# A change to a kernel

A Trainium2 kernel in raw Bass. Each change is traced through the code before it is run; then its result is given, and at the end why.

## The inputs

From the reference program:

~~~python
D_MODEL = 1024
BATCH = 1
SEQ = 1024
DEPTH = 1
HEAD_DIM = 64
FOX_HEADS = 8
FOX_WIDTH = FOX_HEADS * HEAD_DIM
MLSTM_HEADS = 8
MLSTM_QK_DIM = 32
MLSTM_V_DIM = 64
MLSTM_QK_WIDTH = MLSTM_HEADS * MLSTM_QK_DIM
MLSTM_V_WIDTH = MLSTM_HEADS * MLSTM_V_DIM
MIX_WIDTH = FOX_WIDTH + MLSTM_V_WIDTH
CONV_WIDTH = 4
FOX_BLOCK = 128
MLSTM_CHUNK = 64
SPLIT_WIDTHS = (FOX_WIDTH, FOX_WIDTH, FOX_WIDTH, FOX_HEADS,
                MLSTM_QK_WIDTH, MLSTM_QK_WIDTH, MLSTM_V_WIDTH,
                MLSTM_HEADS, MLSTM_HEADS, MLSTM_V_WIDTH)
IN_PROJ_WIDTH = sum(SPLIT_WIDTHS)
N_EXPERTS = 32
TOP_K = 4
D_EXPERT = D_MODEL
SWIGLU_ALPHA = 1.702
SWIGLU_LIMIT = 7.0
MOE_BLOCK = 128
NORM_EPS = 1e-5
kernel_name = "hymba_fox_mlstm_moe_layer"
_drawn_inputs = setup_inputs
def setup_inputs(seed: int = 0) -> dict:
    key = jax.random.key(seed)
    ks = jax.random.split(key, 20)
    n = jax.random.normal
    L = DEPTH
    return {
        "x": n(ks[0], (BATCH, SEQ, D_MODEL), jnp.float32),
        "attn_norm_w": 1.0 + 0.02 * n(ks[1], (L, D_MODEL), jnp.float32),
        "w_in": n(ks[2], (L, D_MODEL, IN_PROJ_WIDTH), jnp.float32) * D_MODEL ** -0.5,
        "fox_f_bias": 3.0 + 0.5 * n(ks[3], (L, FOX_HEADS), jnp.float32),
        "fox_q_norm_w": 1.0 + 0.02 * n(ks[4], (L, HEAD_DIM), jnp.float32),
        "fox_k_norm_w": 1.0 + 0.02 * n(ks[5], (L, HEAD_DIM), jnp.float32),
        "fox_out_norm_w": 1.0 + 0.02 * n(ks[6], (L, FOX_WIDTH), jnp.float32),
        "mlstm_conv_w": 0.5 * n(ks[7], (L, CONV_WIDTH, 2 * MLSTM_QK_WIDTH), jnp.float32),
        "mlstm_i_bias": 0.1 * n(ks[8], (L, MLSTM_HEADS), jnp.float32),
        "mlstm_f_bias": 3.0 + 0.5 * n(ks[9], (L, MLSTM_HEADS), jnp.float32),
        "mlstm_out_norm_w": 1.0 + 0.02 * n(ks[10], (L, MLSTM_V_WIDTH), jnp.float32),
        "w_out": n(ks[11], (L, MIX_WIDTH, D_MODEL), jnp.float32) * MIX_WIDTH ** -0.5,
        "moe_norm_w": 1.0 + 0.02 * n(ks[12], (L, D_MODEL), jnp.float32),
        "router_w": n(ks[13], (L, D_MODEL, N_EXPERTS), jnp.float32) * D_MODEL ** -0.5,
        "router_b": 0.01 * n(ks[14], (L, N_EXPERTS), jnp.float32),
        "expert_w_gate_up": n(ks[15], (L, N_EXPERTS, D_MODEL, 2 * D_EXPERT), jnp.float32) * D_MODEL ** -0.5,
        "expert_b_gate_up": 0.01 * n(ks[16], (L, N_EXPERTS, 2 * D_EXPERT), jnp.float32),
        "expert_w_down": n(ks[17], (L, N_EXPERTS, D_EXPERT, D_MODEL), jnp.float32) * D_EXPERT ** -0.5,
        "expert_b_down": 0.01 * n(ks[18], (L, N_EXPERTS, D_MODEL), jnp.float32),
    }
def setup_inputs(seed=0):
    import zlib
    import numpy as np
    out = dict(_drawn_inputs(seed))
    spreads = {}
    factors = {'mlstm_i_bias': 8.0, 'expert_b_gate_up': 8.0, 'expert_b_down': 8.0}
    for name, (base, spread) in spreads.items():
        noise = np.random.default_rng([zlib.crc32(name.encode()), seed]).standard_normal(out[name].shape)
        drawn = base * np.exp(spread * noise) if base else spread * noise
        out[name] = __import__('jax').numpy.asarray(drawn.astype(out[name].dtype))
    for name, factor in factors.items():
        out[name] = (out[name] * factor).astype(out[name].dtype)
    return out
~~~

## The kernel

This version passes the check below. Parts that the changes do not touch are left out, as marked.

~~~python
import math
import concourse.bass as bass
from concourse import mybir
P = 128
D = 1024
S = 1024
TT = S // P
KT = D // P
H = 8
HD = 64
QK = 32
AUG = HD + 2
# ... lines 13 to 31 left out
def layer_kernel(nc, A, out):
# ... lines 33 to 70 left out
    before = ext.take("before", [P, P])
# ... lines 72 to 111 left out
    CROW, MROW, STK = HD, HD + 2, HD + 2 + 2 * H
# ... lines 113 to 162 left out
    def tok(t):
        return slice(t * P, (t + 1) * P)
# ... lines 165 to 227 left out
    def stage12():
# ... lines 229 to 261 left out
        with nc.Block() as block:
            @block.sync
            def _(sp):
# ... lines 265 to 322 left out
                def raw_rows(j):
# ... lines 324 to 337 left out
                    if j == 4:
                        sp.wait_ge(s_out, OUT_OF["v", 3] + 1)
                        sp.dma_start(KA[CROW:CROW + 2, :, 0:CH].bitcast(f32), dC[:, :, 0:CH]).then_inc(s_kaug, 16)
# ... lines 341 to 894 left out
    QA = r3x.take("QA", [P, 2, H, CH], f32r)
# ... lines 896 to 933 left out
    TURNS = [("prep", t, i) for t in range(2) for i in (2, 3)]
    for t_ in range(4):
        if t_ + 2 <= 4:
            TURNS.extend(("prep", t_ + 2, i) for i in (2, 3))
# ... lines 938 to 940 left out
    for u_ in range(NU):
        if prepared_after(u_):
            TURNS.append(("prep", *prepared_after(u_)))
# ... lines 944 to 948 left out
    TURN_OF = {x: n for n, x in enumerate(TURNS)}
# ... lines 950 to 1008 left out
    rank = r5.take("rank", [P, TT, NE])
    braw = Region(A_X + 60 * KB, 4 * KB).take("braw", [P, 2 * CH])
    sel = Region(A_TR, 4 * KB).take("sel", [P, TT * TOPK, NE])
    r5w = Region(A_X + 64 * KB, 8 * KB)
    oneR = r5w.take("oneR", [P, 2, TOPK, UN])
    tokR = r5w.take("tokR", [P, 2, TOPK, UN], f32r)
    oneU = r5w.take("oneU", [P, 2, TOPK, NUM], f32r)
    prod = Region(A_X + 120 * KB, 4 * KB).take("prod", [P, TT * TOPK, NE])
    G = Region(A_CONST + 2 * P * 4, KB).take("G", [P, TT, NE])
    MAGIC = 12582912.0
    w_gu = A["expert_w_gate_up"][0].rearrange("e (k p) n -> e p k n", p=P)
    w_dn = A["expert_w_down"][0].rearrange("e (k p) n -> e p k n", p=P)
    b_gu, b_dn = A["expert_b_gate_up"][0], A["expert_b_down"][0]
    r6 = Region(A_X, 128 * KB)
    VH = r6.take("VH", [P, 3, KT, CH], f32r)
    A2 = r6.take("A2", [P, KT, 2 * NW], f32r)
    T2 = r6.take("T2", [P, KT, 2 * NW], f32r)
    VL = r6.take("VL", [P, 3, KT, CH], f32r)
    lo2 = r6.take("lo2", [P, CH])
    zz = r6.take("zz", [P, 2, NW])
    u1 = r6.take("u1", [P, CH])
    qa = r6.take("qa", [P, CH])
    r6e = Region(ext.at, 16 * KB)
    yb = r6e.take("yb", [P, 2, CH])
    yl = r6e.take("yl", [P, 2, CH])
    xg = r6e.take("xg", [P, 2, D])
    btT = Region(ext.at + 16 * KB, 2 * KB).take("btT", [P, 2, 2 * GU, NE])
    r6f = Region(ext.at + 16 * KB + 2304, nc.sbuf_usable_end - ext.at - 16 * KB - 2304)
    btab = r6f.take("btab", [P, 2 * CH], f32r)
    hot_e = Region(A_CONST, KB).take("hot_e", [P, 2, P], f32r)
    r6t = Region(A_TR, 4 * KB)
    sg = r6t.take("sg", [P, GU * NW])
    icur = r6f.take("icur", [P, 3], u32)
    bcur = r6f.take("bcur", [P, 2, 2 * GU])
    ecur = r6f.take("ecur", [P, 1])
    warm = r6f.take("warm", [P, 1])
    wbT = r6f.take("wbT", [P, KT])
    HK = KT // 2
    TOP = ALPHA * LIMIT / (1.0 + math.exp(-ALPHA * LIMIT))
    s_raw = [[nc.alloc_semaphore(f"s6_raw{i}{hf}") for hf in range(2)] for i in range(3)]
    s_hi, s_w = nc.alloc_semaphore("s6_hi"), nc.alloc_semaphore("s6_w")
    s_ic, s_xg = nc.alloc_semaphore("s6_ic"), [nc.alloc_semaphore(f"s6_xg{h}") for h in range(2)]
    def load_half(sp, c, e, hf):
        for g in range(2):
            ks = slice(hf * HK + 2 * g, hf * HK + 2 * g + 2)
            if c < GU:
                at = (c % 2) * D + (c // 2) * CH
                src = w_gu[bass.ds(e, 1), :, ks, at:at + CH]
            else:
                src = w_dn[bass.ds(e, 1), :, ks, (c - GU) * CH:(c - GU + 1) * CH]
            sp.dma_start(RAW[:, c % 3, ks], src.rearrange("a p k n -> p (a k) n")).then_inc(s_raw[c % 3][hf], 16)
    def load(sp, c, e):
        load_half(sp, c, e, 0)
        load_half(sp, c, e, 1)
    def bias_of(c):
        return b_gu[:, (c % 2) * D + (c // 2) * CH:(c % 2) * D + (c // 2 + 1) * CH]
    def bias_rows(rows, j):
        return rows[:, j * CH:(j + 1) * CH]
    def split_hi(act, i, hf):
        ks = slice(hf * HK, (hf + 1) * HK)
        act.activation(VH[:, i, ks], RAW[:, i, ks], ACT.Copy).then_inc(s_hi, 1)
    def split_lo(dve, i, hf, rounded):
        dve.wait_ge(s_hi, rounded)
        ks = slice(hf * HK, (hf + 1) * HK)
        dve.tensor_tensor(VL[:, i, ks], RAW[:, i, ks], VH[:, i, ks].bitcast(f32), ALU.subtract).then_inc(s_w, 1)
    def height(h):
        return P if h == 0 else UN
    def gather(pool):
        for h in range(2):
            m = height(h)
            pool.indirect_dma_start(xg[0:m, h], None, dH2, bass.IndirectOffsetOnAxis(ap=icur[0:m, 2 * h:2 * h + 1], axis=0)).then_inc(s_xg[h], 16)
    def stage3():
# ... lines 1081 to 1087 stand in the diff
        s_whi = s3("whi")
        s_oe, s_o, s_sq, s_fsum, s_mix = s3("oe"), s3("o"), s3("sq"), s3("fsum"), s3("mix")
        def s4(n):
            return sem("s4_" + n)
        held.extend([*s_wr[0], *s_wr[1]])
        s_wb, s_rw, s_x, s_st = s4("wb"), s4("rw"), [s4("x0"), s4("x1")], [s4("st0"), s4("st1")]
        s_sh = [s4("sh0"), s4("sh1")]
        s_whi1, s_wlo, s_pr, s_x1, s_ss, s_rs, s_h2, s_rT, s_h2T, s_l, s_lg = (s4(n) for n in ("hi", "w", "product", "x1d", "ss", "rs", "h2", "T", "h2T", "l", "lg"))
        s_M, s_mhi, s_mlo, s_rww = s4("M"), s4("mhi"), s4("mlo"), s4("rww")
        def s5(n):
            return sem("s5_" + n)
        s_it, s_on, s_sel, s_rank, s_one_r, s_tok_r, s_one_u, s_list, s_e = (s5(n) for n in ("iota", "ones", "sel", "rank", "one_r", "tok_r", "one_u", "list", "exp"))
        s_m, s_tab, s_tb, s_ix, s_ixz = s5("m"), s5("tabs"), s5("tab_rows"), s5("idx"), s5("idx_zero")
        s_braw, s_diag, s_exp, s_bt, s_bT, s_btT = s5("braw"), s5("diag"), s5("expert"), s5("btable"), s5("bturned"), s5("btT")
        s_gate = s5("gates")
        HT = TT // 2
        s_wlo0 = s4("w0")
        with nc.Block() as block:
            @block.sync
            def _(sp):
                def tile(t):
                    for i, src in ((1, dQ), (0, dK)):
                        if i == 0 and t < EARLY:
                            continue
                        if i == 0 and t == EARLY:
                            sp.wait_ge(s_vt, TT)
                        if t >= 5:
                            sp.wait_ge(s_T, TURN_OF["prep", t - 2, 2 * i + 1 if t >= EARLY + 2 else 3] + 1)
                        sp.dma_start(qks[t % 2][:, i].rearrange("p h a d -> p (h a d)"), src[tok(t), :]).then_inc(s_ld[i][t % 2], 16)
                tile(3)
                tile(4)
                sp.dma_start(KA[CROW:CROW + 2, :, CH:S].bitcast(f32), dC[:, :, CH:S]).then_inc(s_aug, 16)
                sp.wait_ge(s_hots, 1)
                for h in range(H):
                    sp.dma_start(KA[MROW:STK, h].bitcast(f32).rearrange("p (r c) -> p r c", c=P), bc(hots[MROW:STK, h].unsqueeze(1), [2 * H, TT, P])).then_inc(s_aug, 16)
                for t in range(TT):
                    if t >= 4:
                        sp.wait_ge(s_vt, t - 3)
                    sp.dma_start(vin(t), dV[tok(t), :]).then_inc(s_vl[t % 4], 16)
                sp.dma_start(fw[:], A["fox_out_norm_w"][0].partition_broadcast(P)).then_inc(s_fw, 16)
                for t in range(5, TT):
                    tile(t)
                for b in range(S * TOPK // P, SLOTS // P):
                    if b == S * TOPK // P:
                        sp.wait_ge(s_zero, 1)
                    sp.dma_start(dY[b * P:(b + 1) * P, :].rearrange("p (a c) -> p a c", a=4), bc(zeros[:].unsqueeze(1), [P, 4, 2 * P])).then_inc(s_filled, 16)
                sp.wait_ge(s_S, UNIT_OF[1, H // 2, 0])
                load_out_weights(sp)
                sp.wait_ge(s_filled, 16 * (SLOTS // P - S * TOPK // P))
                sp.wait_ge(s_vt, TT)
                sp.wait_ge(s_T, TURN_OF["prep", TT - 1, 3] + 1)
                sp.dma_start(wb4[:], A["moe_norm_w"][0].partition_broadcast(P)).then_inc(s_wb, 16)
                sp.dma_start(xr[:, 0], x2[tok(0), :]).then_inc(s_x[0], 16)
                sp.wait_ge(s_pv, NU)
                sp.wait_ge(s_T, TURN_OF["out", NHEAD - 1] + 1)
                sp.dma_start(rw[:], A["router_w"][0].rearrange("(k p) e -> p k e", p=P)).then_inc(s_rw, 16)
                sp.dma_start(wbT[:], A["moe_norm_w"][0].rearrange("(k p) -> p k", p=P), allow_slow_non_contiguous=True).then_inc(s_rw, 16)
                sp.dma_start(rb[:], A["router_b"][0].partition_broadcast(P)).then_inc(s_rw, 16)
                for t in range(TT + 1):
                    if 1 <= t < TT:
                        if t >= 2:
                            sp.wait_ge(s_x1, 2 * (t - 1))
                        sp.dma_start(xr[:, t % 2], x2[tok(t), :]).then_inc(s_x[t % 2], 16)
                    if t == 0:
                        for g in range(4):
                            for j in range(2):
                                sp.dma_start(bias_rows(braw[32 * g:32 * g + NE], j), bias_of(j + 2 * (g // 2))).then_inc(s_braw, 16)
                    if t == TT - 1:
                        sp.wait_ge(s_M, TT)
                        load(sp, 0, 0)
                        load(sp, 1, 0)
                    if t >= 1:
                        sp.wait_ge(s_x1, 2 * t)
                        sp.dma_start(dX1[tok(t - 1), :], x1[:, (t - 1) % 2]).then_inc(s_st[(t - 1) % 2], 16)
                        sp.wait_ge(s_h2, t)
                        sp.dma_start(dH2[tok(t - 1), :], h2[:, (t - 1) % 2]).then_inc(s_sh[(t - 1) % 2], 16)
                sp.wait_ge(s_l, TT)
                load(sp, 2, 0)
                for i in range(2):
                    sp.wait_ge(s_st[i], 16 * HT)
                    sp.wait_ge(s_sh[i], 16 * HT)
            @block.gpsimd
            def _(pool):
                link = chain(pool, "s3_pool")
                pool.tensor_copy(causR[:], causal[:])
                pool.tensor_copy(identR[:], ident[:]).then_inc(s_const, 1)
                link(pool.memset(hots[:], 0.0))
                for at in (MROW, MROW + H):
                    link(pool.affine_select(out=hots[:], in_=hots[:], compare_op=ALU.not_equal, fill=1.0,
# ... lines 1177 to 1182 stand in the diff
                    pool.wait_ge(s_ta, BY_ACT["prep", t, g] + 1)
                    pool.tensor_copy(KA[0:HD, 4 * g:4 * g + 4, tok(t)], KB_[0:HD, 4 * g:4 * g + 4, tok(t)]).then_inc(s_ka, 1)
                def head(n):
                    return MIX[:, 4 * (n // H):4 * (n // H) + 4, (n % H) * HD:(n % H + 1) * HD]
                def squares(n):
                    pool.wait_ge(s_o, n + 1)
                    if n >= 2:
                        pool.wait_ge(s_fsum, n - 1)
                    pool.tensor_tensor(sq4[:, n % 2], head(n), head(n), ALU.mult).then_inc(s_sq, 1)
                def finish(n):
                    if n == 0:
                        pool.wait_ge(s_fw, 16)
                    pool.wait_ge(s_fsum, n + 1)
                    link(inv_root(pool, link, fsum[:, n % 2], fsum[:, n % 2], HD))
                    link(pool.tensor_tensor(head(n), head(n), bc(fsum[:, n % 2].unsqueeze(2), [P, 4, HD]), ALU.mult))
                    pool.tensor_tensor(head(n), head(n), bc(fw[:, (n % H) * HD:(n % H + 1) * HD].unsqueeze(1), [P, 4, HD]), ALU.mult).then_inc(s_mix, 1)
                def values_in(t):
                    pool.wait_ge(s_vl[t % 4], 16 * (t // 4 + 1))
                    pool.tensor_copy(VT[:, t, :, 0:HD], vin(t).rearrange("p (h d) -> p h d", h=H)).then_inc(s_vt, 1)
                for t in range(TT):
                    values_in(t)
                for u in range(NU):
                    x = prepared_after(u)
                    if x and x[1] < 2:
                        keys(*x)
                    n = turned_after(u)
                    if n is not None:
                        squares(n)
                        if n >= 1:
                            finish(n - 1)
                finish(NHEAD - 2)
                squares(NHEAD - 1)
                finish(NHEAD - 1)
                pool.wait_ge(s_pv, NU)
                pool.wait_ge(s_S, NU)
                pool.wait_ge(s_T, TURN_OF["out", NHEAD - 1] + 1)
                pool.iota(iotaE[:], pattern=[[1, NE]], base=0, channel_multiplier=0, allow_small_or_imprecise_dtypes=True)
                pool.iota(iotaR[:], pattern=[[1, UN]], base=0, channel_multiplier=0, allow_small_or_imprecise_dtypes=True)
                pool.iota(iotaU[:], pattern=[[1, NUM]], base=0, channel_multiplier=0, allow_small_or_imprecise_dtypes=True)
                pool.iota(srow[:], pattern=[[1, 1]], base=0, channel_multiplier=1, allow_small_or_imprecise_dtypes=True)
                pool.iota(tokid[:], pattern=[[P, TT]], base=0, channel_multiplier=1, allow_small_or_imprecise_dtypes=True).then_inc(s_it, 1)
                pool.tensor_copy(onesR[:], ones[:])
                pool.tensor_copy(beforeR[:], before[:]).then_inc(s_on, 1)
                pool.memset(idxall[:], 0).then_inc(s_ixz, 1)
                pool.wait_ge(s_wb, 16)
                for t in range(TT):
                    pool.wait_ge(s_ss, t + 1)
                    r = rmsB[:, t:t + 1]
                    link(inv_root(pool, link, r, r, D))
                    pool.sem_inc(s_rs, 1)
                    if t >= 2:
                        pool.wait_ge(s_sh[t % 2], 16 * (t // 2))
                    link(pool.tensor_scalar(h2[:, t % 2], x1[:, t % 2], r, None, ALU.mult))
                    pool.tensor_tensor(h2[:, t % 2], h2[:, t % 2], wb4[:], ALU.mult).then_inc(s_h2, 1)
                for i in range(2):
                    pool.wait_ge(s_st[i], 16 * HT)
                    pool.wait_ge(s_sh[i], 16 * HT)
                pool.wait_ge(s_sel, TT)
                pool.tensor_tensor(g4[:], m8[:, :, 0:TOPK], bc(m8[:, :, 0:1], [P, TT, TOPK]), ALU.subtract).then_inc(s_m, 1)
                pool.wait_ge(s_ix, 2)
                pool.tensor_copy(icur[:], idxall[:, 0:3]).then_inc(s_ic, 1)
                pool.wait_ge(s_ic, 1)
                gather(pool)
                pool.wait_ge(s_gate, 1)
                link(pool.tensor_tensor(prod[:], sel[:], bc(g4[:].rearrange("p t k -> p (t k)").unsqueeze(2), [P, TT * TOPK, NE]), ALU.mult))
                by_pick = prod[:].rearrange("p (t k) e -> p t k e", k=TOPK)
                link(pool.tensor_tensor(G[:], by_pick[:, :, 0], by_pick[:, :, 1], ALU.add))
                for k in range(2, TOPK):
                    link(pool.tensor_tensor(G[:], G[:], by_pick[:, :, k], ALU.add))
            @block.scalar
            def _(act):
                def prepared(t, i):
                    n = TURN_OF["prep", t, i]
                    act.wait_ge(s_T, n + 1)
# ... lines 1257 to 1262 left out
                    if t < 4:
                        ins = act.activation(QA[0:HD, t // 4, 4 * g:4 * g + 4, tok(t % 4)], src[HD:P], ACT.Copy)
                    ins.then_inc(s_ta, 1)
                def rows(t):
                    n = TURN_OF["rows", t]
                    act.wait_ge(s_T, n + 1)
                    act.activation(QA[CROW:STK, t // 4, :, tok(t % 4)], bc(ps[6 + n % 2][CROW:STK, 0:P].unsqueeze(1), [STK - CROW, H, P]), ACT.Copy).then_inc(s_ta, 1)
# ... lines 1270 to 1276 left out
                def out_of(n):
                    act.wait_ge(s_pv, [u for u in LASTS if LASTS[u] == n][0] + 1)
                    if n >= 2:
                        act.wait_ge(s_T, TURN_OF["out", n - 2] + 1)
# ... lines 1281 to 1325 left out
                    act.activation(sqr4[:], x1[:, t % 2], ACT.Square, accum_out=rmsB[:, t:t + 1]).then_inc(s_ss, 1)
                for t in range(TT):
                    if t + 1 < TT:
                        mixed_hi(t + 1)
                    if t >= 1:
                        turned_out(t - 1, 0)
                        turned_out(t - 1, 1)
                    if t == 2:
                        act.wait_ge(s_bt, 1)
                        act.wait_ge(s_mix, NHEAD)
                        act.wait_ge(s_filled, 16 * (SLOTS // P - S * TOPK // P))
                        act.activation(btab[:], braw[:], ACT.Copy).then_inc(s_bt, 1)
                    if t == TT - 1:
                        for hf in range(2):
                            act.wait_ge(s_raw[0][hf], 32)
                            split_hi(act, 0, hf)
                        turned_out(t, 0)
                    squares_of(t)
                turned_out(TT - 1, 1)
                def split_first(c, hf):
                    act.wait_ge(s_raw[c][hf], 32)
                    split_hi(act, c, hf)
                act.wait_ge(s_pr, 2 * TT)
                split_first(1, 0)
                act.wait_ge(s_bT, 1)
                act.wait_ge(s_sel, TT)
                for q in range(2):
                    act.activation(btT[:, :, 4 * q:4 * q + 4], ps[q][:, 0:8 * NE].rearrange("p (g i e) -> p g i e", g=2, i=4), ACT.Copy).then_inc(s_btT, 1)
                split_first(1, 1)
                for t in range(TT):
                    act.wait_ge(s_one_r, t + 1)
                    if t >= 2:
                        act.wait_ge(s_list, t - 1)
                    act.activation(tokR[:, t % 2], oneR[:, t % 2], ACT.Copy, scale=tokid[:, t:t + 1]).then_inc(s_tok_r, 1)
                act.wait_ge(s_ixz, 1)
                act.wait_ge(s_list, TT)
                act.activation(idxall[0:UN, 0:SBMAX + 2], ps[7][0:UN, 0:SBMAX + 2], ACT.Copy).then_inc(s_ix, 1)
                act.activation(idxall[UN:P, 0:SBMAX + 2], ps[7][0:UN, 1:SBMAX + 3], ACT.Copy).then_inc(s_ix, 1)
                act.wait_ge(s_m, 1)
                act.activation(g4[:], g4[:], ACT.Exp).then_inc(s_e, 1)
                split_first(2, 0)
                split_first(2, 1)
            @block.vector
            def _(dve):
                link = chain(dve, "s3_dve")
                def queries(t, i):
                    g = i % 2
                    dve.wait_ge(s_ta, BY_ACT["prep", t, i] + 1)
                    dve.tensor_copy(QA[0:HD, t // 4, 4 * g:4 * g + 4, tok(t % 4)], QB[HD:P, t // 4, 4 * g:4 * g + 4, tok(t % 4)]).then_inc(s_qa, 1)
                def biggest(t, h):
                    v = t * H + h
                    dve.wait_ge(s_mx, v + 1)
                    if t >= 2 and h == 0:
                        dve.wait_ge(s_mcol, t - 1)
                    s_in = ps[v % 2][:, 0:(t + 1) * P] if t < 4 else pair(0, (t + 1) * P)
                    dve.tensor_reduce(nmax[:, t % 2, h:h + 1], s_in, X, ALU.max, negate=True).then_inc(s_nmax, 1)
                    if h == H - 1:
                        dve.wait_ge(s_nmax, v + 1)
                        if t >= 2:
                            dve.wait_ge(s_T, TURN_OF["rows", t - 2] + 1)
                        m = mcol[:, t % 2, MROW:MROW + H]
                        link(dve.tensor_copy(m, nmax[:, t % 2]))
                        dve.tensor_tensor(mcol[:, t % 2, MROW + H:STK], nmax[:, t % 2], m.bitcast(f32), ALU.subtract).then_inc(s_mcol, 1)
                def outputs(n):
                    k = TURN_OF["out", n]
                    dve.wait_ge(s_T, k + 1)
                    b = ps[6 + k % 2][:, 0:4 * VA].rearrange("p (t c) -> p t c", t=4)
                    link(dve.reciprocal(rl[:, n % 2], b[:, :, HD]))
                    dve.tensor_tensor(MIX[:, 4 * (n // H):4 * (n // H) + 4, (n % H) * HD:(n % H + 1) * HD], b[:, :, 0:HD],
                                      bc(rl[:, n % 2].unsqueeze(2), [P, 4, HD]), ALU.mult).then_inc(s_o, 1)
                def sums(n):
                    dve.wait_ge(s_sq, n + 1)
# ... lines 1398 to 1412 stand in the diff
                    x = prepared_after(u)
                    if x and x[1] >= 2:
                        queries(*x)
                    n = turned_after(u)
                    if n is not None:
                        outputs(n)
                    if turned_after(u - 2) is not None:
                        sums(turned_after(u - 2))
                    q = split_after(u)
                    if q is not None:
                        dve.wait_ge(s_whi, q + 1)
                        dve.tensor_tensor(WL[:, 0, 2 * q:2 * q + 2], WRAW[0][:, 2 * q:2 * q + 2], WH[:, 0, 2 * q:2 * q + 2].bitcast(f32), ALU.subtract).then_inc(s_wlo0, 1)
                def mixed_lo(t):
                    dve.wait_ge(s_mhi, t + 1)
                    dve.tensor_tensor(XT[:, t % 2, 1].rearrange("p k c -> p (k c)"), pair(1 if t == 0 else 3, D), XT[:, t % 2, 0].bitcast(f32).rearrange("p k c -> p (k c)"), ALU.subtract).then_inc(s_mlo, 1)
                def route(t):
                    dve.wait_ge(s_l, t + 1)
                    dve.wait_ge(s_rs, t + 1)
                    dve.scalar_tensor_tensor(out=logits[:, t], in0=ps[4][:, 0:NE], scalar=rmsB[:, t:t + 1], in1=rb[:], op0=ALU.mult, op1=ALU.add).then_inc(s_lg, 1)
                    dve.wait_ge(s_lg, t + 1)
                    link(dve.max(m8[:, t], logits[:, t]))
                    link(dve.max_index(ix8[:, t], m8[:, t], logits[:, t]))
                    ks = slice(t * TOPK, (t + 1) * TOPK)
                    link(dve.tensor_copy(ixf[:, ks], ix8[:, t, 0:TOPK]))
                    link(dve.tensor_tensor(sel[:, ks], bc(iotaE[:].unsqueeze(1), [P, TOPK, NE]), bc(ixf[:, ks].unsqueeze(2), [P, TOPK, NE]), ALU.is_equal))
                    link(dve.tensor_reduce(selF[:, t], sel[:, ks].rearrange("p k e -> p e k"), X, ALU.add))
                    dve.tensor_copy(selS[:, t], selF[:, t]).then_inc(s_sel, 1)
                def residual(t, c):
                    dve.wait_ge(s_pr, 2 * t + c + 1)
                    if c == 0:
                        dve.wait_ge(s_x[t % 2], 16 * (t // 2 + 1))
                    if c == 0 and t >= 2:
                        dve.wait_ge(s_st[t % 2], 16 * (t // 2))
                        dve.wait_ge(s_ss, t - 1)
                        dve.wait_ge(s_h2, t - 1)
                        dve.wait_ge(s_rT, 2 * (t - 1))
                    cols = slice(c * CH, (c + 1) * CH)
                    dve.tensor_tensor(x1[:, t % 2, cols], xr[:, t % 2, cols], ps[2 * (t % 2) + c], ALU.add).then_inc(s_x1, 1)
                outputs(NHEAD - 1)
                mixed_lo(0)
                sums(NHEAD - 1)
                for q in range(4):
                    dve.wait_ge(s_whi1, q + 1)
                    ks = slice(2 * q, 2 * q + 2)
                    dve.tensor_tensor(WL[:, 1, ks], WRAW[1][:, ks], WH[:, 1, ks].bitcast(f32), ALU.subtract).then_inc(s_wlo, 1)
                dve.wait_ge(s_mix, NHEAD)
                dve.wait_ge(s_rw, 48)
                dve.wait_ge(s_it, 1)
                dve.tensor_tensor(rw[:], rw[:], bc(wbT[:].unsqueeze(2), [P, KT, NE]), ALU.mult).then_inc(s_rww, 1)
                dve.memset(onesE[:], 1.0)
                link(dve.memset(rowkey[:], -1.0))
                for g in range(4):
                    last = dve.tensor_scalar(rowkey[32 * g:32 * g + NE, g // 2:g // 2 + 1], srow[32 * g:32 * g + NE], -32.0 * g, None, ALU.add)
                link(last)
                for t in range(TT):
                    residual(t, 0)
                    if t + 1 < TT:
                        mixed_lo(t + 1)
                    residual(t, 1)
                    if t == 1:
                        dve.wait_ge(s_braw, 16 * 8)
                        up = braw[:, CH:2 * CH]
                        dve.tensor_scalar(up, up, 1.0, None, ALU.add).then_inc(s_bt, 1)
                    if t in (3, 4):
                        dve.wait_ge(s_bt, 2)
                        at = 32 if t == 3 else 96
                        rows = slice(at, at + NE)
                        dve.tensor_tensor(btab[rows], braw[rows], btab[rows].bitcast(f32), ALU.subtract)
                    if t >= 1:
                        route(t - 1)
                route(TT - 1)
                dve.wait_ge(s_rank, 1)
# ... lines 1485 to 1491 left out
                link(dve.tensor_tensor(prod[:].rearrange("p (t k) e -> p t k e", k=TOPK), sel[:].rearrange("p (t k) e -> p t k e", k=TOPK), bc(rank[:].unsqueeze(2), [P, TT, TOPK, NE]), ALU.mult))
                link(dve.tensor_reduce(posf[:], prod[:], X, ALU.add))
                link(dve.tensor_scalar(posu[:], posf[:], 1.0 / UN, -(UN - 1.0) / (2 * UN), ALU.mult, ALU.add))
                link(dve.tensor_scalar(posu[:], posu[:], MAGIC, None, ALU.add))
                link(dve.tensor_scalar(posu[:], posu[:], -MAGIC, None, ALU.add))
                link(dve.scalar_tensor_tensor(out=posr[:], in0=posu[:], scalar=-float(UN), in1=posf[:], op0=ALU.mult, op1=ALU.add))
                for t in range(TT):
                    ks = slice(t * TOPK, (t + 1) * TOPK)
                    if t >= 2:
                        dve.wait_ge(s_tok_r, t - 1)
                    dve.tensor_tensor(oneR[:, t % 2], bc(iotaR[:].unsqueeze(1), [P, TOPK, UN]), bc(posr[:, ks].unsqueeze(2), [P, TOPK, UN]), ALU.is_equal).then_inc(s_one_r, 1)
                    if t >= 2:
                        dve.wait_ge(s_list, t - 1)
                    dve.tensor_tensor(oneU[:, t % 2], bc(iotaU[:].unsqueeze(1), [P, TOPK, NUM]), bc(posu[:, ks].unsqueeze(2), [P, TOPK, NUM]), ALU.is_equal).then_inc(s_one_u, 1)
                link(dve.tensor_scalar(ns[:], nb[:], 1.0 / 3.0, 1.0 / 3.0, ALU.mult, ALU.add))
                link(dve.tensor_scalar(ns[:], ns[:], MAGIC, None, ALU.add))
                link(dve.tensor_scalar(ns[:], ns[:], -MAGIC, None, ALU.add))
                link(dve.tensor_scalar(ns[:, 0:1], ns[:, 0:1], 1.0, None, ALU.max))
                link(dve.tensor_tensor_scan(se[:], onesE[:], ns[:], 0.0, ALU.mult, ALU.add))
                link(dve.tensor_scalar(le[:], se[:], srow[:, 0:1], None, ALU.is_le))
                link(dve.tensor_reduce(entf[:, 0:1], le[:], X, ALU.add))
                link(dve.tensor_scalar(entf[:, 0:1], entf[:, 0:1], float(NE - 1), None, ALU.min))
                dve.tensor_scalar(diag[:], ident[:, 0:SSB + 1], entf[:, 0:1], None, ALU.mult).then_inc(s_diag, 1)
                link(dve.tensor_scalar(hot[:], iotaE[:], entf[:, 0:1], None, ALU.is_equal))
                link(dve.tensor_tensor(ns[:], ns[:], se[:], ALU.subtract))
                link(dve.scalar_tensor_tensor(out=ns[:], in0=ns[:], scalar=3.0, in1=bs[:], op0=ALU.mult, op1=ALU.add))
                link(dve.scalar_tensor_tensor(out=ns[:], in0=srow[:, 0:1].broadcast_to([P, NE]), scalar=3.0, in1=ns[:], op0=ALU.mult, op1=ALU.add))
                link(dve.tensor_tensor(ns[:], ns[:], hot[:], ALU.mult))
                link(dve.tensor_reduce(entf[:, 1:2], ns[:], X, ALU.add))
                link(dve.tensor_tensor(hot[:], be[:], hot[:], ALU.mult))
                link(dve.tensor_reduce(entf[:, 3:4], hot[:], X, ALU.add))
                link(dve.tensor_tensor(entf[:, 2:3], entf[:, 3:4], entf[:, 1:2], ALU.subtract))
                link(dve.tensor_scalar(entf[:, 2:3], entf[:, 2:3], 2.5, None, ALU.is_gt))
                dve.tensor_scalar(entf[:, 1:2], entf[:, 1:2], float(SBMAX - 1), None, ALU.min).then_inc(s_tab, 1)
                dve.tensor_copy(nblk[:], se[0:1, NE - 1:NE])
                dve.tensor_copy(pos[:], posf[:])
                dve.wait_ge(s_exp, 1)
                dve.tensor_copy(expert[:], ps[2][:, 0:SSB + 1])
                dve.wait_ge(s_tb, 1)
                dve.tensor_copy(tab[:].rearrange("a s j -> a j s"), ps[3][0:1, 0:3 * UN].rearrange("a (j s) -> a j s", j=3)[:, :, 0:SSB + 1])
                dve.wait_ge(s_e, 1)
                link(dve.tensor_reduce(gsum[:], g4[:], X, ALU.add))
                link(dve.reciprocal(gsum[:], gsum[:]))
                dve.tensor_tensor(g4[:], g4[:], bc(gsum[:].unsqueeze(2), [P, TT, TOPK]), ALU.mult).then_inc(s_gate, 1)
                split_lo(dve, 0, 0, 1)
                split_lo(dve, 0, 1, 2)
                split_lo(dve, 1, 0, 3)
                split_lo(dve, 1, 1, 4)
                split_lo(dve, 2, 0, 5)
            @block.tensor
            def _(pe):
                def free_turn(n):
                    if n >= 2:
                        x = TURNS[n - 2]
                        if x in BY_ACT:
                            pe.wait_ge(s_ta, BY_ACT[x] + 1)
                        else:
                            pe.wait_ge(s_o, x[1] + 1)
                def prepare(t, i):
                    n = TURN_OF["prep", t, i]
                    if t >= 3:
                        pe.wait_ge(s_ld[i // 2][t % 2], 16 * ((t - (3 if i >= 2 else EARLY)) // 2 + 1))
                    free_turn(n)
                    for h in range(4):
                        raw = qks[t % 2][:, i // 2] if t >= 3 else QRAW[:, t]
                        src = raw[:, 4 * (i % 2) + h].rearrange("p a d -> p (a d)")
                        last = pe.transpose(ps[6 + n % 2][:, h * P:(h + 1) * P], src, ident[:])
                    last.then_inc(s_T, 1)
                def maximum(t, h):
                    v = t * H + h
                    if t < 4 and v >= 2:
                        pe.wait_ge(s_nmax, v - 1)
# ... lines 1564 to 1570 stand in the diff
                        if t >= 4:
                            pe.wait_ge(s_qa, 2 * (t - 4) + h // 4 + 1)
                        else:
                            pe.wait_ge(s_ta, BY_ACT["prep", t, 2 + h // 4] + 1)
                    q = QA[0:MROW, t // 4, h, tok(t % 4)]
                    for g in range(t // 4 + 1):
                        n = min((t + 1) * P - g * CH, CH)
                        o = ps[v % 2] if t < 4 else ps[g]
                        pe.matmul(o[:, 0:n], q, KA[0:MROW, h, g * CH:g * CH + n], start=True, stop=g < t // 4)
                    pe.matmul(o[:, n - P:n], identR[:], causR[:], start=False, stop=True).then_inc(s_mx, 1)
                def rows(t):
                    n = TURN_OF["rows", t]
                    pe.wait_ge(s_mcol, t + 1)
                    free_turn(n)
                    pe.transpose(ps[6 + n % 2][0:STK, 0:P], mcol[:, t % 2].bitcast(f32), ident[:]).then_inc(s_T, 1)
                def scores(u):
                    s, h, j = UNITS[u]
                    c0 = P * max(0, j - 4 * s)
                    n = CH - c0
                    if u >= 2:
                        pe.wait_ge(s_P, u - 1)
                    if h == 0 and j == 0:
                        pe.wait_ge(s_ta, BY_ACT["rows", 4 * s + 3] + 1)
                    if u == 0:
                        pe.wait_ge(s_aug, 16 * (1 + H))
                        pe.wait_ge(s_const, 2)
                    o = ps[2 + u % 2][:, 0:n]
                    pe.matmul(o, KA[0:STK, h, tok(j)], QA[0:STK, s, h, c0:CH], start=True, stop=False)
                    last = pe.matmul(o, KB_[:, h, tok(j)], QB[:, s, h, c0:CH], start=False, stop=j < 4 * s)
                    if j >= 4 * s:
                        last = pe.matmul(o[:, 0:P], identR[:], causTR[:], start=False, stop=True)
                    last.then_inc(s_S, 1)
                def values(u):
                    s, h, j = UNITS[u]
                    c0 = P * max(0, j - 4 * s)
                    n = s * H + h
                    if h == 0:
                        pe.wait_ge(s_vt, j + 1)
                    if j == 0 and n >= 2:
                        pe.wait_ge(s_oe, n - 1)
                    pe.wait_ge(s_P, u + 1)
                    pe.matmul(ps[4 + n % 2][0:VA, c0:CH], VT[:, j, h], PR[:, u % 2, 0:CH - c0], start=j == 0, stop=j == 4 * s + 3).then_inc(s_pv, 1)
                def turn_out(n):
                    k = TURN_OF["out", n]
                    pe.wait_ge(s_oe, n + 1)
                    free_turn(k)
                    for t in range(4):
                        last = pe.transpose(ps[6 + k % 2][:, t * VA:(t + 1) * VA], OE[0:VA, n % 2, tok(t)], ident[0:VA, 0:VA])
                    last.then_inc(s_T, 1)
                for t in range(2):
# ... lines 1621 to 1627 stand in the diff
                    if t + 2 <= 4:
                        for i in (2, 3):
                            prepare(t + 2, i)
                    if t >= 1:
                        rows(t - 1)
                rows(3)
                scores(0)
                for u in range(NU):
                    if u + 1 < NU:
                        scores(u + 1)
                    for v in maxima_after(u):
                        maximum(4 + v // H, v % H)
                    if prepared_after(u):
                        prepare(*prepared_after(u))
                    if rows_after(u) is not None:
                        rows(rows_after(u))
                    if turned_after(u) is not None:
                        turn_out(turned_after(u))
                    values(u)
                def mixed(t):
                    if t == 0:
                        pe.wait_ge(s_mix, H)
                    if t >= 2:
                        pe.wait_ge(s_mlo, t)
                    if t == HT:
                        pe.wait_ge(s_mix, NHEAD)
                    if t == 1:
                        pe.wait_ge(s_o, NHEAD)
                    for k in range(KT):
                        src = MIX[:, t, k * P:(k + 1) * P] if k < 4 else MY[:, t, (k - 4) * P:(k - 3) * P]
                        last = pe.transpose((ps[2 + k // 4] if t == 0 else ps[6 + k // 4])[:, (k % 4) * P:(k % 4 + 1) * P], src, ident[:])
                    last.then_inc(s_M, 1)
                def project(t, c):
                    for k in range(KT):
                        if t == 0 and c == 1 and k % 2 == 0:
                            pe.wait_ge(s_wlo, k // 2 + 1)
                        last = mm3(pe, ps[2 * (t % 2) + c], XT[:, t % 2, 0, k], XT[:, t % 2, 1, k], WH[:, c, k], WL[:, c, k], k == 0, k == KT - 1)
                    last.then_inc(s_pr, 1)
                def later_tiles(t):
                    pe.wait_ge(s_sel, t + 1)
                    n = TT - t
                    o = ps[6][:, (t + 1) * NE:(TT + 1) * NE].rearrange("p (a e) -> p a e", e=NE)
                    pe.matmul(o, onesR[:], bc(selS[:, t:t + 1], [P, n, NE]), start=t == 0, stop=False)
                def turn(t, g):
                    pe.wait_ge(s_x1, 2 * t + g + 1)
                    if t >= 1 and g == 0:
                        pe.wait_ge(s_lg, t)
                    for i in range(4):
                        k = 4 * g + i
                        last = pe.transpose(ps[4 + g][:, i * P:(i + 1) * P], x1[:, t % 2, k * P:(k + 1) * P], ident[:])
                    last.then_inc(s_rT, 1)
                def router(t):
                    if t == 0:
                        pe.wait_ge(s_rww, 1)
                    for k in range(KT):
                        if k % 4 == 0:
                            pe.wait_ge(s_h2T, 2 * t + k // 4 + 1)
                        last = pe.matmul(ps[4][:, 0:NE], h2T[:, k], rw[:, k], start=k == 0, stop=k == KT - 1)
                    last.then_inc(s_l, 1)
                mixed(0)
                turn_out(NHEAD - 1)
                pe.wait_ge(s_wlo0, 4)
                for t in range(TT):
                    pe.wait_ge(s_mlo, t + 1)
                    if t >= 2:
                        pe.wait_ge(s_x1, 2 * (t - 1))
                    project(t, 0)
                    if t + 1 < TT:
                        mixed(t + 1)
                    if t >= 1:
                        turn(t - 1, 0)
                        turn(t - 1, 1)
# ... lines 1700 to 2194 left out
~~~

## The check

Each version is built for the chip and then run in the instruction-level simulator with its race detector on. The run must end, and the outputs must be finite and agree with the reference within bounds. A version can fail by a data race, a semaphore race, a deadlock, NaN or inf, wrong values, a read of memory that it has not written, or a refusal by the build. The simulator fills memory that was never written with NaN and refuses most reads of bytes that still belong to an earlier tile.

## Change 1, to the kernel above

~~~diff
--- before.py
+++ after.py
@@ -1081,7 +1081,7 @@
         def s3(n):
             return sem("s3_" + n)
         s_ld, s_vl = [[s3(f"ld{i}{b}") for b in range(2)] for i in range(2)], [s3(f"vl{b}") for b in range(4)]
-        s_one = s3("one")
+        s_one, s_one1 = s3("one"), s3("one1")
         s_fw, s_aug, s_const, s_hots, s_zero, s_filled, s_vt = (s3(n) for n in ("outw", "aug", "const", "hots", "zero", "filled", "vt"))
         s_T, s_ta, s_ka, s_qa = s3("T"), s3("turn_act"), s3("ka"), s3("qa")
         s_mx, s_nmax, s_mcol, s_S, s_P, s_pv = s3("mx"), s3("nmax"), s3("mcol"), s3("S"), s3("P"), s3("pv")
@@ -1177,6 +1177,10 @@
                                             base=-at, pattern=[[-1, H], [0, P]], channel_multiplier=1))
                 pool.sem_inc(s_hots, 1)
                 pool.tensor_copy(causTR[:], causalT[:]).then_inc(s_const, 1)
+                pool.wait_ge(s_const, 2)
+                pool.wait_ge(s_T, TURN_OF["prep", 2, 3] + 1)
+                pool.memset(QA[CROW:CROW + 2, 1].bitcast(f32), 1.0).then_inc(s_one1, 1)
+                pool.wait_ge(s_one1, 1)
                 pool.memset(zeros[:], 0.0).then_inc(s_zero, 1)
                 pool.memset(VT[:, :, :, HD:VA], 1.0)
                 def keys(t, g):
@@ -1398,15 +1402,19 @@
                     if n >= 2:
                         dve.wait_ge(s_mix, n - 1)
                     dve.tensor_reduce(fsum[:, n % 2], sq4[:, n % 2], X, ALU.add).then_inc(s_fsum, 1)
-                dve.memset(QA[CROW:CROW + 2, 0].bitcast(f32), 1.0).then_inc(s_one, 1)
+                def ones_of(t):
+                    dve.memset(QA[CROW:CROW + 2, 0, :, tok(t)].bitcast(f32), 1.0).then_inc(s_one, 1)
+                ones_of(0)
                 link(dve.memset(mcol[:].bitcast(f32), 0.0))
                 link(dve.memset(mcol[:, :, CROW:CROW + 2].bitcast(f32), 1.0))
+                ones_of(1)
                 for t in range(4):
                     for h in range(H):
                         biggest(t, h)
+                    if t + 2 < 4:
+                        ones_of(t + 2)
                 for i in (2, 3):
                     queries(4, i)
-                dve.memset(QA[CROW:CROW + 2, 1].bitcast(f32), 1.0).then_inc(s_one, 1)
                 for u in range(NU):
                     for v in maxima_after(u):
                         biggest(4 + v // H, v % H)
@@ -1564,7 +1572,9 @@
                     if t >= 4:
                         pe.wait_ge(s_nmax, v)
                     if t == 4 and h == 0:
-                        pe.wait_ge(s_one, 2)
+                        pe.wait_ge(s_one1, 1)
+                    if t < 4 and h == 0:
+                        pe.wait_ge(s_one, t + 1)
                     if h % 4 == 0:
                         if t >= EARLY:
                             pe.wait_ge(s_ka, 2 * (t - EARLY) + h // 4 + 1)
@@ -1621,7 +1631,6 @@
                     for i in (2, 3):
                         prepare(t, i)
                 pe.wait_ge(s_const, 1)
-                pe.wait_ge(s_one, 1)
                 for t in range(4):
                     for h in range(H):
                         maximum(t, h)
~~~

### Trace

1. Hunks, in order.
- Semaphores: `s_one1` is added beside `s_one`.
- Pool: after the `causTR` copy come waits `s_const >= 2` and `s_T >= TURN_OF["prep", 2, 3] + 1`, a memset of `QA[CROW:CROW + 2, 1]` with `s_one1` +1, and a Pool wait on `s_one1`. Then `zeros` and `VT` follow as before.
- Vector: the whole half-0 ones memset becomes four `ones_of(t)` slices of 128 columns for all 8 heads. The half-1 memset after `queries(4, i)` goes.
- PE `maximum`: at t == 4, h == 0 it waits `s_one1 >= 1`; at t < 4, h == 0 it waits `s_one >= t + 1`.
- PE main: the wait `s_one >= 1` before the first maxima goes.

2. Shapes. HD = 64, so CROW = 64, MROW = 66 and STK = 82. `QA` is `[P, 2, H, CH]`. With `tok(t)` of 128 columns and t = 0..3, the four slices cover columns 0..511 of every head, CH being 512 (two `CH` columns pieces make D). Partitions 64 and 65 are all written, as by the old memset. The Pool memset covers partitions 64..65, 8 x 512 values of half 1, the same bytes as the removed one. It is SBUF, fp32 through a bitcast, which GPSIMD can write; no PSUM operand is involved.

3. Does every maximum read written ones? `q = QA[0:MROW, t // 4, h, tok(t % 4)]` reads partitions 0..65.
- t = 0: wait `s_one >= 1`, met by `ones_of(0)`, which wrote columns 0..127.
- t = 1: `s_one >= 2`, from `ones_of(1)`, columns 128..255.
- t = 2: `s_one >= 3`, from `ones_of(2)`, issued after `biggest(0, 7)`.
- t = 3: `s_one >= 4`, from `ones_of(3)`, after `biggest(1, 7)`.
- t = 4..7: half 1. PE waited on `s_one1` at (4, 0), and later maxima follow on the same queue.
Heads 1..7 follow head 0's wait on PE. All reads are covered by a completed write.

4. Could one increment of `s_one` stand for another? All printed ones come from VectorE, a strict FIFO queue, in the order 0, 1, 2, 3. Threshold t + 1 therefore names slice t. `s_one1` has one increment and two waits at 1.

5. Does the interleaving stall Vector and PE against each other? PE needs `ones_of(2)` before `maximum(2, 0)`. Vector reaches it after `biggest(0, 0..7)`, needing `s_mx` 1..8, which PE gives in `maximum(0, *)`. `ones_of(3)` needs `s_mx` 16, from `maximum(1, 7)`, before PE's wait at t = 3. In `biggest` the waits on `s_mcol` and on `TURN_OF["rows", t - 2]` start at t = 2; PE issues `rows(0)` in its t = 1 trip, ahead of `maximum(2, 0)`. `biggest(3, *)` comes after `ones_of(3)` and waits for nothing from it except through PE. The chain always points backwards.

6. Who else writes partitions 64..65 of `QA`? ScalarE `rows(t)` writes `QA[CROW:STK, t // 4, :, tok(t % 4)]`, which includes them. Could it race with `ones_of(t)`? PE `rows(t)` waits `s_mcol >= t + 1`; that follows `s_nmax` of (t, 7), which follows `s_mx` of `maximum(t, 7)`, which follows PE's wait on `s_one >= t + 1`. So the memset is complete before the ScalarE write. `rows(0)` may run beside `ones_of(3)`, but those are different columns. The same chain through `s_one1` orders the Pool memset before `rows(4)` and its successors.

7. ScalarE's `QA[0:HD, ...]` copies and Vector's `queries` touch partitions 0..63 only, so they are disjoint from the memsets.

8. Value of the Pool wait on `s_T`. `TURNS` begins with ("prep",0,2), (0,3), (1,2), (1,3), then at t_ = 0 ("prep",2,2), (2,3). Thus `TURN_OF["prep", 2, 3]` is 5 and the wait is at 6. PE issues in that order: four prepares, `maximum(0, 0..7)`, then `prepare(2, 2)` and `prepare(2, 3)`. The transposes finish in program order, so 6 means every printed read of `QRAW[:, 0..2]` is over.

9. Can Pool's new block close a cycle? Before turn 5 PE needs `s_const >= 1` (Pool, before the block), `s_one >= 1` (Vector), `s_nmax` (Vector) and, in `free_turn`, `s_ta` for turns 2 and 3.
- `prepare` for t < 3 waits for no load.
- `maximum(0, *)` must not need `s_ka`, which Pool gives only later. That wait is under `if t >= EARLY`. The sync queue runs `tile(3)` and `tile(4)` before the `dV` loads, and `tile(EARLY)` waits `s_vt >= TT`, which needs those loads. An `EARLY` of 3 or 4 would hang the passing kernel, and the index `(t - EARLY) // 2 + 1` at t >= 3 rules out less sensibly used values; so t = 0 has no such wait.
- The sync queue's `s_hots` wait is met before the block. Its waits on `s_vt` and `s_zero` are met after it, and PE does not need them before turn 5.
ScalarE's `prepared` begins with `s_T`; its lines 1257 to 1262 are left out, so a wait there is not visible. No printed wait closes a cycle.

10. `s_const >= 2` on Pool: its two printed increments, `identR` and `causTR`, stand before the wait on the same engine. `scores(0)` already waits for 2. It can be met and it makes the constants' copies complete before the memset.

11. The moved write is earlier than before: is half 1 free? Previously the first write there was `queries(4, 2)` after turn ("prep", 4, 2). Candidates for an older owner:
- `QRAW`: closed by `s_T >= 6`.
- sources of the constant copies: closed by `s_const >= 2`.
- `qks`: tiles 5..7 are loaded there for turns prepared while half 1 is in use, so it cannot share it.
- `zeros`, `vin`, `hots`: `queries(4, *)` wrote half 1 with no printed wait on `s_filled`, `s_vt` or `s_aug`, so sharing would already have raced.
- `KA`, `KB_`, `QB`: live along with half 1.
The line that places `QA` against `QRAW` is left out, but no printed reader between turns 5 and ("prep", 4, 2) fits.

12. Pool neighbours. The wait on `s_one1` completes the memset before `zeros` and `VT` are filled. GPSIMD cores do not order each other, but no following Pool instruction reads the ones. On Vector, the `mcol` memsets keep their `link` waits; `ones_of(1)` touches another buffer.

13. Removed pieces. The old `s_one >= 1` on PE is replaced at (0, 0), before any `QA` read. The old `s_one >= 2` is replaced by `s_one1`. Vector's removed memset carried no wait of its own. No other printed line waits on `s_one`. One more semaphore against the 256 on the core, of which some are reserved, is small.

14. Weighing. The riskiest new access is the early Pool memset of half 1. It is closed below by `pool.wait_ge(s_T, TURN_OF["prep", 2, 3] + 1)` and above by `pe.wait_ge(s_one1, 1)`. The slices of half 0 are each closed by `pe.wait_ge(s_one, t + 1)`. The remaining doubt is the unprinted placement of `QA` and the unprinted ScalarE lines. The forecast is that the version passes.

Verdict before the run: it passes the check (chance of passing: 86 in 100).

### Result

The version passed the check. It also gave the right result on a Trainium2 chip.

## Why change 1 passed

A near version failed with a data race:

~~~text
RaceCondition: Serialization hazard (Pool instruction with Q7 core 4 writing SBUF partitions 64-79 then Pool instruction with Q7 core 0 writing SBUF partitions 64-79): the earlier instruction is Pool instruction #151 and engine Pool is only synchronized with Pool instructions through #150 when the current instruction issues; two Q7 cores both reading, or both writing, the same 16 SBUF partitions at the same time can corrupt data and hang the Pool engine (seen on trn2 hardware). Make the Pool engine wait for the earlier instruction's completion before it issues the current one.
Earlier instruction:
[cut]
~~~

From that version to this one:

~~~diff
--- before.py
+++ after.py
@@ -1178,5 +1178,8 @@
                 pool.sem_inc(s_hots, 1)
                 pool.tensor_copy(causTR[:], causalT[:]).then_inc(s_const, 1)
+                pool.wait_ge(s_const, 2)
+                pool.wait_ge(s_T, TURN_OF["prep", 2, 3] + 1)
                 pool.memset(QA[CROW:CROW + 2, 1].bitcast(f32), 1.0).then_inc(s_one1, 1)
+                pool.wait_ge(s_one1, 1)
                 pool.memset(zeros[:], 0.0).then_inc(s_zero, 1)
                 pool.memset(VT[:, :, :, HD:VA], 1.0)
~~~

The change moves the half-1 ones memset from Vector to Pool, and it is the one printed Pool write here that starts at partition 64: `QA[CROW:CROW + 2, 1]`. Its neighbours `causTR[:]` and `zeros[:]` most likely start at partition 0 (their declarations are left out). Q7 cores are counted from the operand's start partition. Core 4 therefore writes partitions 64-79 in the neighbours, while core 0 writes them in the memset.

The Trainium skill's GPSIMD page says consecutive Pool instructions are not a barrier between Q7 cores. The message adds that two cores both writing the same 16 partitions can corrupt data and hang the engine.

The near version lacked the waits. Its message has core 4 first and core 0 second. That order fits the `causTR` copy as the earlier instruction (likely #151) and the `QA` memset as the later one; the cut message names neither. `pool.wait_ge(s_const, 2)` closes this pair, because the `causTR` copy carries the second `s_const` increment.

The mirrored pair, the memset's core 0 and then core 4 in `zeros`, is closed by `pool.wait_ge(s_one1, 1)`. The near version stopped before showing it, so a failure there is not run. The added `s_T` wait most likely guards older users of the bytes, but the line that places `QA` is left out; what happens without that wait alone is also not run.

The trace in hindsight. The forecast was right, but the trace reached it without the hazard that the added waits chiefly close. Step 10 saw that `s_const >= 2` completes the copies before the memset. Step 12 saw that the `s_one1` wait completes the memset before `zeros`. Both orders are true, but step 12 asked only whether a later Pool instruction "reads the ones"; the danger is two cores writing partitions 64-79. Step 14 then named only the `s_T` wait as closing the memset from below, whereas `s_const >= 2` closes the near version's pair.

Steps 9 and 11 rested on left-out lines: the value of `EARLY`, the ScalarE lines and the placement of `QA`. The pass settles that no deadlock or reported race arose from them in this version.

To carry over. When a write is moved to Pool with a start partition other than its neighbours', map the Q7 cores from each operand's start. Check for a completion wait on both sides wherever different cores write the same 16 partitions.
